# A change to a kernel

A Trainium2 kernel in raw Bass. Each change is traced through the code before it is run; then its result is given, and at the end why.

## The inputs

From the reference program:

~~~python
D_MODEL = 2048
BATCH = 1
SEQ = 512
DEPTH = 1
CHUNK = 64
D_RWKV = D_MODEL // 2
D_HGRN = D_MODEL - D_RWKV
RWKV_HEAD = 64
RWKV_HEADS = D_RWKV // RWKV_HEAD
DECAY_RANK = max(32, int(round(1.8 * D_RWKV ** 0.5 / 32)) * 32)
A_RANK = max(32, int(round(1.8 * D_RWKV ** 0.5 / 32)) * 32)
VRES_RANK = max(32, int(round(1.3 * D_RWKV ** 0.5 / 32)) * 32)
HGRN_EXPAND = 128
HGRN_HEADS = D_HGRN // HGRN_EXPAND
HGRN_HEAD_V = D_HGRN // HGRN_HEADS
RWKV_COLS = 4 * D_RWKV + DECAY_RANK + A_RANK
HGRN_COLS = 4 * D_HGRN
IN_COLS = RWKV_COLS + HGRN_COLS
ALPHA = (2 * DEPTH) ** 0.25
BETA = (8 * DEPTH) ** -0.25
LN_EPS = 1e-5
GN_EPS = 64e-5
RMS_EPS = 1e-5
LB_FLOOR = 1e-30
DEPTH_2 = 2
Q_BLOCK = 128
N_MIXERS = 2
EPS = 1e-6
A_HEADS = 16
A_NOPE = 128
A_ROPE = 64
A_QK = A_NOPE + A_ROPE
A_V = 128
A_Q_LORA = 512
A_KV_LORA = 512
A_WIDTH = A_HEADS * A_V
A_IN = A_Q_LORA + A_KV_LORA + A_ROPE + A_WIDTH
ROPE_THETA = 10000.0
B_HEADS = 8
B_HD = 128
B_V = 2 * B_HD
def setup_inputs(seed=0):
    out = dict(first_inputs(seed))
    for name, value in second_inputs(seed + 1).items():
        if name != "x":
            out[name + "_2"] = value
    return out
def setup_inputs(seed=0):
    import zlib
    import numpy as np
    out = dict(_drawn_inputs(seed))
    spreads = {}
    factors = {'w_decay_up': 8.0,
     'a0': 5.928,
     'k_k': 8.0,
     'k_a': 5.586,
     'ln_x_w': 5.898,
     'ln_x_b': 8.0,
     'g_norm_w': 4.612,
     'a_norm_2': 8.0,
     'a_q_norm_2': 8.0,
     'a_kv_norm_2': 8.0,
     'a_q_gain_2': 8.0,
     'a_k_gain_2': 8.0,
     'b_norm_2': 3.537,
     'b_q_gain_2': 6.818,
     'b_k_gain_2': 6.805,
     'b_lambda_q2_2': 11.087,
     'b_subln_2': 62.168,
     'b_lambda_k1_2': 4.473}
    for name, (base, spread) in spreads.items():
        noise = np.random.default_rng([zlib.crc32(name.encode()), seed]).standard_normal(out[name].shape)
        drawn = base * np.exp(spread * noise) if base else spread * noise
        out[name] = __import__('jax').numpy.asarray(drawn.astype(out[name].dtype))
    for name, factor in factors.items():
        out[name] = (out[name] * factor).astype(out[name].dtype)
    return out
~~~

## The kernel

This version passes the check below. Parts that the changes do not touch are left out, as marked.

~~~python
from contextlib import ExitStack
import numpy as np
import concourse.bass as bass
from concourse import mybir
ACT = mybir.ActivationFunctionType
ALU = mybir.AluOpType
AX = mybir.AxisListType
F32 = mybir.dt.float32
F32R = mybir.dt.float32r
I32 = mybir.dt.int32
P = 128
SEQ = 512
D_MODEL = 2048
KB = D_MODEL // P
TB = SEQ // P
# ... lines 16 to 18 left out
PAIRS = D_RWKV // P
# ... lines 20 to 65 left out
H_LEVELS = (64, 32, 16, 8, 4, 2, 1)
# ... lines 67 to 104 left out
CH_EYE, CH_LEVEL = 0, 2 * P
CH_RESET = CH_LEVEL + P * len(H_LEVELS)
CH_END = CH_RESET + SEQ
class Steps:
    def __init__(self, sem, names):
        self.sem, self.order, self.at = sem, names.split(), 0
        self.n = len(self.order)
        assert len(set(self.order)) == self.n
    def done(self, name, turn=0):
        return turn * self.n + (self.order.index(name) + 2)
# ... lines 115 to 122 left out
    def after(self, turns=1):
        return turns * self.n + 1
T_LORA = 0
T_RWKV = T_LORA + 1
T_HGRN = T_RWKV + 4 * PAIRS
T_OUT1 = T_HGRN + 4 * H_HEADS
# ... lines 129 to 145 left out
def tokens(ap, width):
    return ap.rearrange("p (c t) -> p c t", t=width)
def spread(ap, n, width):
    return ap.unsqueeze(2).to_broadcast([ap.shape[0], n, width])
def repeat(ap, n):
    return ap.unsqueeze(1).to_broadcast([ap.shape[0], n, ap.shape[1]])
# ... lines 152 to 154 left out
def build(nc, io):
    stack = ExitStack()
    with stack:
        sem = lambda name: stack.enter_context(nc.semaphore(name))
        steps_of = {"pe": [], "act": [], "dve": []}
        def steps(name, names):
            steps_of[name.split("_")[-1]].append(sem(name))
            return Steps(steps_of[name.split("_")[-1]][-1], names)
# ... lines 163 to 165 left out
        proj = [stack.enter_context(nc.psum_tensor(f"proj{b}", [P, 512], F32)) for b in range(4)]
# ... lines 167 to 206 left out
        tile_free = sem("tile_free")
# ... lines 208 to 234 left out
        def split_weights(pool):
            def split(s, unit, turn, pieces=PIECES):
# ... lines 237 to 242 left out
                for q in range(pieces):
                    pool.wait_ge(hi_done, PIECES * unit + q + 1)
                    pool.tensor_tensor(part(lo_v, s, q), part(raw_v, s, q), part(hi_v, s, q).bitcast(F32),
                                       ALU.subtract).then_inc(w_split, 1)
# ... lines 247 to 346 left out
        def start_act(act):
# ... lines 348 to 355 left out
            act.activation(half1[:, 0:N1], par1[:, 0:N1], ACT.Copy, scale=0.5).then_inc(S1_ACT.mark("half1"), 1)
            act.wait_ge(S1_DVE.sem, S1_DVE.done("lb_d"))
            act.activation(lbt[:, 16:24], lbt[:, 8:16], ACT.Exp).then_inc(S1_ACT.mark("e_lb"), 1)
            act.wait_ge(S1_DVE.sem, S1_DVE.done("lb_rest"))
            act.activation(lbt[:, 56:64], lbt[:, 40:48], ACT.Ln, scale=2.0 ** 60).then_inc(S1_ACT.mark("l_floor"), 1)
            act.activation(lbs[:, 8:16], lbt[:, 48:56], ACT.Ln).then_inc(S1_ACT.mark("l_rest"), 1)
            stage_end(act, 1, [(S1_ACT.sem, S1_ACT.after())])
        def start_dve(dve):
            for n in range(KB):
                dve.wait_ge(S1_ACT.sem, S1_ACT.done(f"hi{n}"))
                dve.tensor_tensor(x_blocks(1, n), tokens(work[n % 4][:, :], P), x_blocks(0, n).bitcast(F32),
                                  ALU.subtract).then_inc(S1_DVE.mark(f"lo{n}"), 1)
# ... lines 368 to 372 left out
            dve.tensor_tensor(lbt[:, 8:16], logits, lbt[:, 0:8], ALU.subtract).then_inc(S1_DVE.mark("lb_d"), 1)
# ... lines 374 to 378 left out
            dve.tensor_tensor(lbt[:, 0:8], lbt[:, 32:40], lbt[:, 32:40], ALU.subtract).then_inc(S1_DVE.mark("lb"), 1)
# ... lines 380 to 387 left out
            dve.tensor_tensor(lbs[:, 16:24], lbs[:, 8:16], lbs[:, 0:8], ALU.subtract).then_inc(S1_DVE.mark("l_diff"), 1)
            stage_end(dve, 1, [(S1_DVE.sem, S1_DVE.after())])
        RSQRT = "half_bits guess rx rh rw rv ry sx sh out_"
        def rsqrt_steps(dve, steps, turn, scratch, y, w, out, tag=""):
            n = out.shape[1]
            x, h = (scratch[:, k * n:(k + 1) * n] for k in range(2))
            done = lambda ins, name: ins.then_inc(steps.mark(tag + name), 1)
# ... lines 395 to 433 left out
        PR_DVE = steps("prep_dve", "d_k s_k kx d_r s_r a lw kt km L rk Lx ss " + RSQRT + " rsx K kkn kka B ends A R d_v s_v")
# ... lines 435 to 437 left out
        RW_DVE = steps("rw_dve", "bv mB0 mB1 mK0 mK1 tt1 tt2 T1 d_z s_z " +
                       lv("Y{0} X{0} T{0}").replace("Y2", "Y2 zz").replace(f" T{LEVELS[-1]}", "") + " " +
# ... lines 440 to 465 left out
        ends = small[:, 48:56]
# ... lines 467 to 469 left out
        HEADS = (slice(0, 64), slice(64, 128))
# ... lines 471 to 627 left out
        def rwkv_prep_act(act, p):
# ... lines 629 to 631 left out
            act.activation(a_gate, work[1][:, :], ACT.Tanh, bias=h1("a0", p), scale=0.5).then_inc(PR_ACT.mark("ta"), 1)
            act.activation(log_w, work[2][:, :], ACT.Tanh, bias=h1("w0", p), scale=0.5).then_inc(PR_ACT.mark("tw"), 1)
# ... lines 634 to 638 left out
            act.activation(e_inc, log_l, ACT.Exp).then_inc(PR_ACT.mark("einc"), 1)
            act.activation(e_neg, log_l, ACT.Exp, scale=-1.0).then_inc(PR_ACT.mark("eneg"), 1)
            yield
            need(PR_DVE, "Lx")
            act.activation(e_exc, e_exc, ACT.Exp).then_inc(PR_ACT.mark("eexc"), 1)
        def turn_heads(act, dst, bank):
            for q in range(2):
                for h in range(2):
                    ins = act.activation(dst.rearrange("p (b q d) -> p b q d", q=2, d=64)[HEADS[h], :, q],
                                         work[bank][:, :].rearrange("p (b h d) -> p b h d", h=2, d=64)[HEADS[q], :, h],
                                         ACT.Copy)
            return ins
        def rwkv_within_act(act, p):
# ... lines 652 to 656 left out
            act.activation(gate, sh[:, Z_], ACT.Tanh, scale=0.5).then_inc(RW_ACT.mark("tz"), 1)
        def rwkv_chunks_act(act, p, prep):
            need = lambda steps, name: act.wait_ge(steps.sem, steps.done(name, p))
            need(RW_DVE, f"X{LEVELS[-1]}")
            for c in range(1, NC_R - 1):
# ... lines 662 to 665 left out
                act.activation(st_d[:, :], st[:, old], ACT.Copy, scale=ends[:, c:c + 1])\
# ... lines 667 to 676 left out
        def rwkv_dve(dve):
            for j in range(4):
                ins = dve.memset(y[:, j * Y0:j * Y0 + 1], 0.0)
            ins.then_inc(LORA_DVE.mark("zero_y"), 1)
            dve.wait_ge(tile_free, T_LORA + 1)
            dve.wait_ge(LORA_DVE.sem, LORA_DVE.done("zero_y"))
            dve.tensor_tensor(diff, y_prev(0), yt(0), ALU.subtract).then_inc(LORA_DVE.mark("d"), 1)
# ... lines 684 to 694 left out
        def shift(dve, p, j, steps, name):
            dve.wait_ge(tile_free, T_RWKV + 4 * p + j + 1)
            dve.wait_ge(steps.sem, steps.so_far(p))
            dve.tensor_tensor(diff, y_prev(j), yt(j), ALU.subtract).then_inc(steps.mark("d_" + name), 1)
# ... lines 699 to 702 left out
        def rwkv_prep_dve(dve, p):
            need = lambda steps, name: dve.wait_ge(steps.sem, steps.done(name, p))
            chain = lambda: dve.wait_ge(PR_DVE.sem, PR_DVE.so_far(p))
            done = lambda ins, name: ins.then_inc(PR_DVE.mark(name), 1)
# ... lines 707 to 721 left out
            done(dve.tensor_scalar(k_mod, a_gate, 1.0, p1("k_a", p), ALU.subtract, ALU.mult), "kt")
# ... lines 723 to 733 left out
            done(dve.tensor_tensor(e_exc, log_l, log_w, ALU.subtract), "Lx")
# ... lines 735 to 758 left out
            done(dve.tensor_copy(ends, tokens(e_inc, 64)[:, :, 63]), "ends")
            done(dve.scalar_tensor_tensor(ar[:, :, 0, :], tokens(kk, 64), -1.0, tokens(e_exc, 64),
                                          ALU.mult, ALU.mult), "A")
            done(dve.tensor_tensor(ar[:, :, 1, :], tokens(sh[:, R_], 64), tokens(e_inc, 64), ALU.mult), "R")
            yield
            yield from shift(dve, p, V_, PR_DVE, "v")
        def rwkv_within_dve(dve, p):
            need = lambda steps, name: dve.wait_ge(steps.sem, steps.done(name, p))
            chain = lambda: dve.wait_ge(RW_DVE.sem, RW_DVE.so_far(p))
            done = lambda ins, name: ins.then_inc(RW_DVE.mark(name), 1)
# ... lines 769 to 772 left out
            for name, dst, banks in (("B", nb, (3, 1)), ("K", nk, (0, 2))):
                for half in range(2):
                    need(RW_PE, f"A{name}{half}")
                    done(dve.tensor_tensor(dst[:, 4 * half:4 * half + 4],
                                           work[banks[half]][:, :].rearrange("p (c x t) -> p c x t", c=4, x=2),
                                           mask_ar.unsqueeze(1).to_broadcast([P, 4, 2, 64]), ALU.mult),
# ... lines 779 to 788 left out
            for n, m in enumerate(LEVELS):
# ... lines 790 to 805 left out
        def rwkv_chunks_dve(dve, p, prep):
            need = lambda steps, name: dve.wait_ge(steps.sem, steps.done(name, p))
            chain = lambda: dve.wait_ge(RW_DVE.sem, RW_DVE.so_far(p))
            done = lambda ins, name: ins.then_inc(RW_DVE.mark(name), 1)
            need(RW_ACT, "Ks")
            for c in range(NC_R):
# ... lines 812 to 822 left out
                need(RW_PE, f"S{c}")
                new = slice(((c + 1) % 2) * 64, ((c + 1) % 2) * 64 + 64)
                if c == 0:
                    done(dve.tensor_scalar(st[:, new], work[0][:, 128:192], ends[:, 0:1], None, ALU.mult), f"S{c}")
                else:
                    need(RW_ACT, f"Sd{c}")
                    need(RW_PE, f"O{c - 1}")
                    done(dve.scalar_tensor_tensor(st[:, new], work[0][:, 128:192], ends[:, c:c + 1], st_d[:, :],
                                                  ALU.mult, ALU.add), f"S{c}")
                run(prep, PREP_DVE_OPS[c][2])
            run(prep, 1)
            need(RW_PE, f"O{NC_R - 1}")
            chain()
            done(dve.tensor_reduce(small[:, 24:32], tokens(work[3][:, :], 64), AX.X, ALU.add), "gmean")
            chain()
            done(dve.scalar_tensor_tensor(tokens(g_cen, 64), spread(small[:, 24:32], NC_R, 64), -1.0 / 64,
                                          tokens(work[3][:, :], 64), ALU.mult, ALU.add), "gcen")
            need(RW_ACT, "gsq")
            done(dve.tensor_reduce(small[:, 24:32], tokens(g_sq, 64), AX.X, ALU.add), "gvar")
            chain()
            done(dve.tensor_scalar(work[3][:, 0:8], small[:, 24:32], 1.0 / 64, GN_EPS, ALU.mult, ALU.add), "gvar2")
            rsqrt(dve, RW_DVE, p, work[3][:, 0:16], small[:, 24:32], small[:, 40:48], small[:, 32:40], "g_")
            chain()
            done(dve.tensor_tensor(tokens(g_cen, 64), tokens(g_cen, 64), spread(small[:, 32:40], NC_R, 64), ALU.mult),
                 "on")
            run(prep)
            need(RW_ACT, "back")
            done(dve.scalar_tensor_tensor(g_out, g_out, h1("gn_w", p), bonus, ALU.mult, ALU.add), "o1")
            chain()
            done(dve.scalar_tensor_tensor(mix_v[:, bass.ds(p, 1), :].rearrange("p a t -> p (a t)"), g_out, h1("gn_b", p),
                                          gate, ALU.add, ALU.mult), "out")
        class OutStage:
            def __init__(self, tag, number, unit, tile, source, o_hi, o_lo):
                self.number, self.unit, self.tile = number, unit, tile
                self.source, self.o_hi, self.o_lo = source, o_hi, o_lo
                self.hi = steps(f"{tag}_hi_act", " ".join(f"hi{k}" for k in range(KB)))
                self.lo = steps(f"{tag}_lo_dve", " ".join(f"lo{k}" for k in range(KB)))
                self.sum = sem(f"{tag}_sum")
        def out_half(pe, st_, i, j, h):
            unit, tile = st_.unit + 8 * i + 4 * h + j, st_.tile + 4 * i + j
            pe.wait_ge(w_split, PIECES * (unit + 1))
            if h == 0:
                pe.wait_ge(tile_free, tile - 3)
            s = (st_.unit + j) % SLOTS
            for k in range(UNIT_KB):
                b = h * UNIT_KB + k
                pe.wait_ge(st_.lo.sem, st_.lo.done(f"lo{b}"))
                mm = multiply(pe, proj[j % 4][:, :], hi_v[:, s, k], lo_v[:, s, k],
                              st_.o_hi[b], st_.o_lo[b], b == 0, b == KB - 1)
                if k == UNIT_KB - 1:
                    mm.then_inc(w_used, 1)
                yield
        def out_first_halves(pe, st_):
            for j in range(4):
                yield from out_half(pe, st_, 0, j, 0)
        def out_last_unit(st_, i, j):
            return st_.unit + 8 * i + 4 + j
        def out_weights(sp, st_, w):
            with sp.Fori(0, KB // 4) as i:
                for h in range(2):
                    for j in range(4):
                        slot = (st_.unit + j) % SLOTS
                        load_unit(sp, st_.unit + 8 * i + 4 * h + j, slot,
                                  [(raw_v[:, slot, 4 * q:4 * q + 4],
                                    w[k:k + 512, bass.ds((4 * i + j) * P, P)].rearrange("(k p) c -> p k c", p=P))
                                   for q, k in ((0, 1024 * h), (1, 1024 * h + 512))])
        def out_split_act(act, st_, blocks):
            for k in blocks:
                act.activation(st_.o_hi[k], st_.source[:, k], ACT.Copy).then_inc(st_.hi.mark(f"hi{k}"), 1)
        def out_split_dve(dve, st_, blocks):
            for k in blocks:
                dve.wait_ge(st_.hi.sem, st_.hi.done(f"hi{k}"))
                dve.tensor_tensor(st_.o_lo[k], st_.source[:, k], st_.o_hi[k].bitcast(F32),
                                  ALU.subtract).then_inc(st_.lo.mark(f"lo{k}"), 1)
        FIRST, LAST = range(UNIT_KB), range(UNIT_KB, KB)
        def flat(ap):
            return ap.rearrange("p a t -> p (a t)")
        o_hi4 = tokens(nc.alloc_sbuf_tensor_at("o_hi4", [P, KB * SEQ], F32R, offset=stage_start)[:, :], SEQ)
        o_lo4 = tokens(nc.alloc_sbuf_tensor_at("o_lo4", [P, KB * SEQ], F32R, offset=o_start)[:, :], SEQ)
        OUT1 = OutStage("out1", 4, U_OUT1, T_OUT1, mix_v, *([v[:, b] for b in range(KB)] for v in (o_hi4, o_lo4)))
# ... lines 903 to 910 stand in the diff
            hg_steps.append(f"Q{m} K{m}")
            hg_steps.append("att" if n == 0 else "m{0} a{0}".format(H_LEVELS[n - 1]))
        hg_steps.append("m1 a1 S1 S2 S3 ms " + RSQRT + " o1 out")
        HG_DVE = steps("hg_dve", " ".join(hg_steps))
        hgrn_consts = sem("hgrn_consts")
        a3 = Arena(nc, stage_start + 4 * UNIT_KB * SEQ, nc.sbuf_usable_end)
        c_hgrn = a3.take("c_hgrn", CH_END)
        hy = a3.take("hy", 4 * SEQ)
        hyt = tokens(hy[:, :], SEQ)
        sig = a3.take("sig", 2 * SEQ)
        ht = [a3.take(f"hg_tmp{n}", SEQ) for n in range(10)]
        de = [a3.take(f"decay{n}", SEQ) for n in range(2)]
        qe = [a3.take(f"q_level{n}", SEQ // 2) for n in range(2)]
        ke = [a3.take(f"k_level{n}", SEQ // 2) for n in range(2)]
        masked = a3.take("masked", SEQ // 2)
        att = a3.take("att", SEQ)
        i_t = a3.take("i_tok", SEQ)
        kd_t = a3.take("kd_tok", SEQ)
        hst = a3.take("h_state", 2 * P)
        h_small = a3.take("h_small", 3 * 4)
        HQ, HZ, HF, HI = range(4)
        def in_pairs(v):
            return v.rearrange("p (g q t) -> p g q t", q=2, t=P)
        def straight_and_back(v):
            v = in_pairs(v)
            return v[:, :, 0], v[:, :, 1, ::-1]
        def blocks(v, m, h):
            return v.rearrange("p g (x h m) -> p g x h m", h=2, m=m)[:, :, :, h]
        HGRN_COL = (0, 3 * D_HGRN, D_HGRN, 2 * D_HGRN)
        def hgrn_project(pe, h):
            for j in range(4):
                yield from project(pe, U_HGRN + 8 * h + 2 * j, T_HGRN + 4 * h + j, j, U_HGRN + 2 * j)
        def hgrn_pe(pe):
            part = hgrn_project(pe, 1)
            for parts in hgrn_mix_pe(pe, 0, 14):
                run(part, 2 * parts)
            run(part)
            with pe.Fori(2, H_HEADS) as i:
                part = hgrn_project(pe, i)
                for parts in hgrn_mix_pe(pe, i - 1):
                    run(part, 2 * parts)
                run(part)
            part = out_first_halves(pe, OUT1)
            for parts in hgrn_mix_pe(pe, H_HEADS - 1):
                run(part, 2 * parts)
            run(part)
            stage_end(pe, 3, [(HG_PE.sem, HG_PE.after(H_HEADS))])
        def hgrn_mix_pe(pe, h, before=12):
            need = lambda steps, name: pe.wait_ge(steps.sem, steps.done(name, h))
            yield 2
            pe.wait_ge(HG_DVE.sem, HG_DVE.after(h))
            pe.wait_ge(tile_free, T_HGRN + 4 * h + HI + 1)
            for name, src, bank in (("it", hyt[:, HI], 1), ("kd", ht[9][:, :], 2)):
                if name == "kd":
                    yield before - 2
                    need(HG_DVE, "kd")
                for c in range(TB):
                    mm = pe.transpose(work[bank][:, c * P:(c + 1) * P], src[:, c * P:(c + 1) * P], ident)
                mm.then_inc(HG_PE.mark(name), 1)
            for c in range(TB):
                cs = slice(c * P, (c + 1) * P)
                mm = pe.matmul(work[3][:, cs], ht[2][:, cs], sig[:, cs], start=True, stop=True)
            mm.then_inc(HG_PE.mark("diag"), 1)
            for n, m in enumerate(H_LEVELS):
                yield 2
                need(HG_DVE, f"K{m}")
                if n == 0:
                    need(HG_ACT, "kd")
                if n == 1:
                    need(HG_DVE, "att")
                if n >= 2:
                    need(HG_DVE, f"m{H_LEVELS[n - 2]}")
                for g in range(TB // 2):
                    gs = slice(g * P, (g + 1) * P)
                    mm = pe.matmul(work[2 + n % 2][:, gs], ke[n % 2][:, gs], qe[n % 2][:, gs], start=True, stop=True)
                mm.then_inc(HG_PE.mark(f"L{m}"), 1)
            for c in range(TB - 1):
                cs = slice(c * P, (c + 1) * P)
                mm = pe.matmul(work[1][:, cs], kd_t[:, cs], i_t[:, cs], start=True, stop=True)
            mm.then_inc(HG_PE.mark("KV"), 1)
            yield 2
            need(HG_DVE, "a1")
            for c in range(TB):
                cs = slice(c * P, (c + 1) * P)
                if c:
                    need(HG_DVE, f"S{c}")
                    pe.matmul(work[0][:, cs], hst[:, (c % 2) * P:(c % 2) * P + P], ht[5][:, cs],
                              start=True, stop=False)
                pe.matmul(work[0][:, cs], i_t[:, cs], att[:, cs], start=(c == 0), stop=True)\
                  .then_inc(HG_PE.mark(f"O{c}"), 1)
            yield 1
            need(HG_ACT, "osq")
            for b in range(TB):
                mm = pe.matmul(work[2][:, b:b + 1], ht[8][:, b * P:(b + 1) * P], ones[:, 0:1], start=True, stop=True)
            mm.then_inc(HG_PE.mark("ss"), 1)
            yield 2
            need(HG_DVE, "out_")
            for b in range(TB):
                mm = pe.transpose(work[3][:, b * P:(b + 1) * P], h_small[:, 4 + b:5 + b].to_broadcast([P, P]), ident)
            mm.then_inc(HG_PE.mark("inv"), 1)
        def hgrn_act(act):
            act.preload_act_table_set("natural_log_exp_and_others")
            act.dma_start(c_hgrn[:, :], io["c_hgrn"]).then_inc(hgrn_consts, 16)
            def take_tiles(h):
                for j in range(4):
                    tile_done(act, U_HGRN + 8 * h + 2 * j + 1)
                    if j == HI:
                        for q, out in enumerate(straight_and_back(hyt[:, j])):
                            ins = act.activation(out, in_pairs(proj[j][:, :])[:, :, q], ACT.Copy)
                    else:
                        ins = act.activation(hyt[:, j], proj[j][:, :], ACT.Copy)
                    ins.then_inc(tile_free, 1)
            take_tiles(0)
            with act.Fori(1, H_HEADS) as i:
                hgrn_mix_act(act, i - 1)
                take_tiles(i)
            hgrn_mix_act(act, H_HEADS - 1)
            OUT1.hi.marked_in_loop(UNIT_KB)
            stage_end(act, 3, [(HG_ACT.sem, HG_ACT.after(H_HEADS))])
        def hgrn_mix_act(act, h):
            need = lambda steps, name: act.wait_ge(steps.sem, steps.done(name, h))
            chain = lambda: act.wait_ge(HG_ACT.sem, HG_ACT.so_far(h))
            step = lambda name, out, in_, func, **kw: act.activation(out, in_, func, **kw)\
# ... lines 1034 to 1062 stand in the diff
            step("ekd", t[7], t[7], ACT.Exp)
            for n, m in enumerate(H_LEVELS):
                need(HG_DVE, f"D{m}")
                d_even, d_odd = halves(de[n % 2][:, :], m)
                e_even, e_odd = halves(work[n % 2][:, :], m)
                act.activation(e_odd, d_odd, ACT.Exp)
                step(f"E{m}", e_even, d_even, ACT.Exp, scale=-1.0)
                if n == 0:
                    need(HG_PE, "kd")
                    step("kd", kd_t[:, :], work[2][:, :], ACT.Copy)
            need(HG_PE, "O3")
            step("o", t[7], work[0][:, :], ACT.Copy)
            chain()
            step("osq", t[8], t[7], ACT.Square)
        def hgrn_dve(dve):
            dve.wait_ge(hgrn_consts, 16)
            with dve.Fori(0, H_HEADS) as h:
                hgrn_mix_dve(dve, h)
            OUT1.lo.marked_in_loop(UNIT_KB)
            stage_end(dve, 3, [(HG_DVE.sem, HG_DVE.after(H_HEADS))])
        def hgrn_mix_dve(dve, h):
            need = lambda steps, name: dve.wait_ge(steps.sem, steps.done(name, h))
            chain = lambda: dve.wait_ge(HG_DVE.sem, HG_DVE.so_far(h))
# ... lines 1086 to 1120 stand in the diff
                chain()
                done(dve.tensor_tensor(tokens(de[n % 2][:, :], 2 * m), b,
                                       b[:, :, m - 1:m].to_broadcast([P, SEQ // (2 * m), 2 * m]), ALU.subtract), f"D{m}")
            def add_level(n):
                m = H_LEVELS[n]
                need(HG_PE, f"L{m}")
                chain()
                done(dve.tensor_tensor(tokens(masked[:, :], P), tokens(work[2 + n % 2][:, 0:SEQ // 2], P),
                                       repeat(c_hgrn[:, CH_LEVEL + P * n:CH_LEVEL + P * (n + 1)], TB // 2), ALU.mult),
                     f"m{m}")
                _, odd = halves(att[:, :], m)
                chain()
                done(dve.tensor_tensor(odd, odd, masked[:, :].rearrange("p (x m) -> p x m", m=m), ALU.add), f"a{m}")
            differences(0)
            for n, m in enumerate(H_LEVELS):
                if n + 1 < len(H_LEVELS):
                    differences(n + 1)
                need(HG_ACT, f"E{m}")
                if n >= 2:
                    need(HG_PE, f"L{H_LEVELS[n - 2]}")
                e_odd = halves(work[n % 2][:, :], m)[1]
                q_odd = halves(sig[:, 0:SEQ], m)[1]
                done(dve.tensor_tensor(qe[n % 2][:, :].rearrange("p (x m) -> p x m", m=m), q_odd, e_odd, ALU.mult),
                     f"Q{m}")
                for q, e in enumerate(straight_and_back(work[n % 2][:, :])):
                    ins = dve.tensor_tensor(blocks(tokens(ke[n % 2][:, :], P), m, q), blocks(in_pairs(t[2])[:, :, q], m, q),
                                            blocks(e, m, q), ALU.mult)
                done(ins, f"K{m}")
                if n == 0:
                    need(HG_PE, "diag")
                    done(dve.tensor_tensor(tokens(att[:, :], 2 * P), tokens(work[3][:, :], 2 * P),
                                           repeat(c_hgrn[:, CH_EYE:CH_EYE + 2 * P], TB // 2), ALU.mult), "att")
                else:
                    add_level(n - 1)
            add_level(len(H_LEVELS) - 1)
            need(HG_PE, "KV")
            for c in range(1, TB):
                new = hst[:, (c % 2) * P:(c % 2) * P + P]
                kv = work[1][:, (c - 1) * P:c * P]
                if c == 1:
                    done(dve.tensor_copy(new, kv), "S1")
                else:
                    chain()
                    if c == 3:
                        need(HG_PE, "O1")
                    done(dve.scalar_tensor_tensor(new, hst[:, ((c - 1) % 2) * P:((c - 1) % 2) * P + P],
                                                  t[6][:, c * P - 1:c * P], kv, ALU.mult, ALU.add), f"S{c}")
            need(HG_PE, "ss")
            done(dve.tensor_scalar(work[2][:, 16:20], work[2][:, 0:4], 1.0 / P, RMS_EPS, ALU.mult, ALU.add), "ms")
            rsqrt(dve, HG_DVE, h, work[2][:, 16:24], h_small[:, 0:4], h_small[:, 8:12], h_small[:, 4:8])
            need(HG_PE, "inv")
            done(dve.tensor_tensor(t[9], t[7], work[3][:, :], ALU.mult), "o1")
            chain()
            done(dve.scalar_tensor_tensor(mix_v[:, bass.ds(PAIRS + h, 1), :].rearrange("p a t -> p (a t)"), t[9],
                                          p1("g_norm", h), sig[:, SEQ:2 * SEQ], ALU.mult, ALU.mult), "out")
        def token_sums(pe, bank, block, column):
            for b in range(TB):
                mm = pe.matmul(bank[:, bass.ds(column(b), 1)], block[:, b * P:(b + 1) * P], ones[:, 0:1],
                               start=True, stop=True)
            return mm
        STRIP = 32
        def strip(bank, row):
            return bank[row * STRIP:(row + 1) * STRIP, :]
        def row_sums(pe, bank, row, block, left=None, first=True, last=True):
            left = ones[:, 0:STRIP] if left is None else left
            return pe.matmul(strip(bank, row), left, block, start=first, stop=last)
        def rows_by_token(pe, bank, rows):
            pe.sem_inc(pe_waited, 1)
            for b in range(TB):
                mm = pe.transpose(bank[:, b * P:(b + 1) * P], rows[:, b * P:(b + 1) * P], ident)
            return mm
        def rows_in(bank, x, n):
            return bank[:, :].rearrange("p (b r z) -> p r b z", r=4, z=STRIP)[:, x:x + n, :, 0]
        def token_values(pe, bank, values):
            for b in range(TB):
                mm = pe.transpose(bank[:, b * P:(b + 1) * P], values[:, b:b + 1].to_broadcast([P, P]), ident)
            return mm
        a4 = Arena(nc, stage_start, nc.sbuf_usable_end)
        assert a4.at == OUT1.o_hi_at
        a4.at += 4 * KB * SEQ
# ... lines 1201 to 1240 left out
        def out1_dve(dve):
# ... lines 1242 to 1246 left out
            def add_tile(i, j):
# ... lines 1248 to 1260 left out
                dve.tensor_tensor(d4[:, :], res[:, c], work[1][:, :], ALU.subtract).then_inc(d_made, 1)
# ... lines 1262 to 1302 left out
        POS = steps("pos_dve", "pos chunk chunk2 ccol ccol2 mk0 mk1 mk2 mk3 ang t n r1 r2 r3 r4 clip "
# ... lines 1304 to 1310 left out
        MLA_BANK = lambda j: (j + 1) % 4
# ... lines 1312 to 1360 left out
        def lat_act(act):
            pos = io["positions_2"]
            act.dma_start(pos_i[:, :], pos.to_broadcast([P, SEQ])).then_inc(pos_loaded, 16)
            act.dma_start(pos_col_i[:, :], pos.rearrange("a (b t) -> t (a b)", t=P), allow_slow_non_contiguous=True)\
               .then_inc(pos_loaded, 16)
            for k in range(KB):
                act.wait_ge(LN_DVE.sem, LN_DVE.done(f"n{k}"))
                act.activation(mix_v[:, k], mix_v[:, k], ACT.Identity, bias=p2("ln_b", k)).then_inc(LN_ACT.mark(f"h{k}"), 1)
                act.wait_ge(LN_ACT.sem, LN_ACT.done(f"h{k}"))
                act.activation(xh[k], mix_v[:, k], ACT.Copy, scale=p2("a_norm", k)).then_inc(LN_ACT.mark(f"hi{k}"), 1)
# ... lines 1371 to 1376 left out
            def gate_tanhs(i):
                for j in range(4):
                    act.wait_ge(tile_free, T_GATE + 4 * i + j + 1)
                    act.activation(g_tanh[j % 2][:, :], g_raw[j % 2][:, :], ACT.Tanh, scale=0.5).then_inc(gate_tanh, 1)
            gate_tanhs(0)
            act.wait_ge(POS.sem, POS.done("clip"))
# ... lines 1383 to 1408 left out
        def lat_dve(dve):
            chain = lambda: dve.wait_ge(LN_DVE.sem, LN_DVE.so_far())
            done = lambda ins, name: ins.then_inc(LN_DVE.mark(name), 1)
# ... lines 1412 to 1417 left out
            done(dve.scalar_tensor_tensor(n_small[:, 32:36], ed2, LN_EPS, n_small[:, 16:20], ALU.add, ALU.subtract), "var")
# ... lines 1419 to 1424 left out
            def low(k):
                dve.wait_ge(LN_ACT.sem, LN_ACT.done(f"hi{k}"))
                done(dve.scalar_tensor_tensor(xl[k], mix_v[:, k], p2("a_norm", k), xh[k].bitcast(F32),
                                              ALU.mult, ALU.subtract), f"lo{k}")
            for k in range(KB):
                done(dve.tensor_tensor(mix_v[:, k], res[:, k], work[2][:, :], ALU.subtract), f"c{k}")
# ... lines 1431 to 1455 left out
            done = lambda ins, name: ins.then_inc(POS.mark(name), 1)
# ... lines 1457 to 1469 left out
            def reduce(out, names):
                for k, (name, part) in enumerate(zip(names, TWO_PI_PARTS)):
# ... lines 1472 to 1474 left out
            ts("n", n, n, MAGIC, None, ALU.subtract)
            reduce(sin[:, :], ("r1", "r2", "r3", "r4"))
            ts("clip", sin[:, :], sin[:, :], 3.1415925, -3.1415925, ALU.min, ALU.max)
            ts("t2", n, ang, float(0.5 / np.pi), 0.25, ALU.mult, ALU.add)
            ts("n2", n, n, MAGIC, MAGIC, ALU.add, ALU.subtract)
# ... lines 1480 to 1543 left out
        def latent_norm(dve, x, name):
            chain = lambda: dve.wait_ge(LN2_DVE.sem, LN2_DVE.so_far())
            done = lambda ins, step: ins.then_inc(LN2_DVE.mark(step), 1)
# ... lines 1547 to 1559 left out
        def latent_low(dve, k):
            dve.wait_ge(LN2_ACT.sem, LN2_ACT.done(f"hi{k}"))
            dve.tensor_tensor(lat_lo[:, k], normed(k), lat_hi[:, k].bitcast(F32), ALU.subtract)\
# ... lines 1563 to 1585 left out
        MA_DVE = steps("mla_dve", "qc qs qrr ms msk " + RSQRT + " lq0 k0 kr0 lqr0 lk0 lkr0 k1 kr1 " +
                       piped("sc{0} nb{0}", "rec{0} p{0}", "g{0}", (1, 0, 2))
                       .replace("nb0", "nb0 lq1").replace("nb1", "nb1 lk1").replace("nb2", "nb2 lqr1").replace("nb3", "nb3 lkr1"))
# ... lines 1589 to 1603 left out
        kr_hi = [a6.over(f"mla_k_rope_hi{h}", at, SEQ, F32R)[:, :] for h, at in enumerate((r_all_at, lat_sq_at))]
# ... lines 1605 to 1634 left out
        def mla_project(pe, i):
            unit, tile = U_MLA + 4 * i, T_MLA + 7 * i
            for j in range(7):
# ... lines 1638 to 1640 left out
                for n, k in enumerate(BLOCKS_OF[j]):
# ... lines 1642 to 1761 left out
        def mla_heads_act(act, p, split=lambda blocks: None):
# ... lines 1763 to 1791 left out
            for k in pipe:
                if k < HB:
                    need(MA_DVE, f"nb{k}")
                    act.activation(m_e[k % 2][:, :], m_sc[k % 2][:, :], ACT.Exp, bias=m_row[:, 2 + k % 2:3 + k % 2],
                                   scale=m_small[:, k:k + 1], accum_out=m_row[:, 4 + k % 2:5 + k % 2])\
# ... lines 1797 to 1813 left out
        def take_tile(dve, p, j):
# ... lines 1815 to 1821 left out
            if j == 2:
                dve.wait_ge(MA_ACT.sem, MA_ACT.done("sq2", p))
                ins = dve.tensor_scalar(dst, proj[MLA_BANK(j)][:, :], p2("q_rope"), None, ALU.mult)
            else:
                ins = dve.tensor_copy(dst, proj[MLA_BANK(j)][:, :])
            ins.then_inc(tile_free, 1)
# ... lines 1828 to 1830 left out
        def mla_heads_dve(dve, p, take_next, split=lambda blocks: None):
            need = lambda steps, name: dve.wait_ge(steps.sem, steps.done(name, p))
            chain = lambda: dve.wait_ge(MA_DVE.sem, MA_DVE.so_far(p))
            done = lambda ins, name: ins.then_inc(MA_DVE.mark(name), 1)
# ... lines 1835 to 1852 left out
            def low(out, x, high, name):
                need(MA_ACT, "h" + name)
                done(dve.tensor_tensor(out, x, high.bitcast(F32), ALU.subtract), "l" + name)
# ... lines 1856 to 1950 left out
        def norm_b_high(act, blocks):
            for k in blocks:
                act.activation(xh[k], mix_v[:, k], ACT.Copy, scale=p2("b_norm", k)).then_inc(NB_ACT.mark(f"hi{k}"), 1)
        def norm_b_low(dve, blocks):
            for k in blocks:
                dve.wait_ge(NB_ACT.sem, NB_ACT.done(f"hi{k}"))
                dve.scalar_tensor_tensor(xl[k], mix_v[:, k], p2("b_norm", k), xh[k].bitcast(F32),
                                         ALU.mult, ALU.subtract).then_inc(NB_DVE.mark(f"lo{k}"), 1)
# ... lines 1959 to 1981 left out
        dq_lo, dk_lo = ([a11.over(f"diff_{x}_lo{c}", dq_at + 4 * SEQ * (2 * n + c), SEQ, F32R) for c in range(2)]
                        for n, x in enumerate("qk"))
# ... lines 1984 to 2015 left out
        DP_DVE = steps("dist_dve", "l1 l2 qk sub pos chunk chunkf col colc colcf " +
# ... lines 2017 to 2021 left out
        DI_ACT = steps("diff_act", "sq0 sq1 sq2 sq3 rows vt0 vt1 hq0 hq1 t0 hk0 hk1 t1 " + dpiped("ea{0} eb{0}", "pT{0}", "o{0}") + " osq0 osq1")
# ... lines 2023 to 2035 left out
        def diff_pe(pe):
# ... lines 2037 to 2047 left out
            pe.wait_ge(DP_DVE.sem, DP_DVE.done("l2"))
# ... lines 2049 to 2086 left out
        def diff_heads_pe(pe, p):
            need = lambda steps, name: pe.wait_ge(steps.sem, steps.done(name, p))
            for k in dpipe:
                if k < TB:
                    qs = slice(k * P, (k + 1) * P)
                    for c, x in enumerate("ab"):
# ... lines 2093 to 2128 left out
        def diff_act(act):
            pos = io["positions_2"]
            act.dma_start(d_pos_i[:, :], pos.to_broadcast([P, SEQ])).then_inc(dpos_loaded, 16)
# ... lines 2132 to 2136 left out
            for b in range(TB):
                act.activation(dist[:, b], d_pos[:, :], ACT.Abs, bias=d_col[:, b:b + 1]).then_inc(DP_ACT.mark(f"d{b}"), 1)
            act.wait_ge(DP_PE.sem, DP_PE.done("lam"))
            act.activation(lam[:, 2:4], work[2][:, 0:2], ACT.Exp).then_inc(DP_ACT.mark("lexp"), 1)
# ... lines 2141 to 2148 left out
        def diff_heads_act(act, p, before_scores=lambda: None):
            need = lambda steps, name: act.wait_ge(steps.sem, steps.done(name, p))
            act.wait_ge(DI_DVE.sem, DI_DVE.after(p))
            for j, x in enumerate((d_q[0], d_q[1], d_k[0], d_k[1])):
# ... lines 2153 to 2162 left out
            def gate_tanh_of(x):
                act.wait_ge(tile_free, T_DIFF + 8 * p + 7 + x)
                act.activation(d_gt[:, :], d_gr[:, :], ACT.Tanh, scale=0.5).then_inc(DI_ACT.mark(f"t{x}"), 1)
# ... lines 2166 to 2171 left out
            for k in dpipe:
                if k < TB:
                    for c, x in enumerate("ab"):
# ... lines 2175 to 2177 left out
                        act.activation(d_e[c][:, :], d_sc[c][:, :], ACT.Exp, bias=d_row[:, 2 + c:3 + c],
                                       scale=d_small[:, 4 * c + k:4 * c + k + 1], accum_out=d_row[:, 4 + c:5 + c])\
# ... lines 2180 to 2190 left out
            for x in range(2):
                act.activation(d_sq[x][:, :], d_v[:, x * SEQ:(x + 1) * SEQ], ACT.Square).then_inc(DI_ACT.mark(f"osq{x}"), 1)
        def diff_dve(dve):
# ... lines 2194 to 2196 left out
            done = lambda ins, name: ins.then_inc(DP_DVE.mark(name), 1)
# ... lines 2198 to 2222 left out
            done(dve.tensor_tensor(lam[:, 4:5], lam[:, 2:3], lam[:, 3:4], ALU.subtract), "lam")
# ... lines 2224 to 2231 left out
        def diff_heads_dve(dve, p, before_scores=lambda: None):
            need = lambda steps, name: dve.wait_ge(steps.sem, steps.done(name, p))
            chain = lambda: dve.wait_ge(DI_DVE.sem, DI_DVE.so_far(p))
            done = lambda ins, name: ins.then_inc(DI_DVE.mark(name), 1)
# ... lines 2236 to 2246 left out
            for j, dst in enumerate((d_q[0][:, :], d_q[1][:, :], d_k[0][:, :], d_k[1][:, :], d_v[:, 0:SEQ],
# ... lines 2248 to 2258 left out
            def low(c, out, x, high, name):
                need(DI_ACT, f"h{name}{c}")
                done(dve.tensor_tensor(out[c][:, :], x[c][:, :], high[c][:, :].bitcast(F32), ALU.subtract), f"l{name}{c}")
# ... lines 2262 to 2272 left out
            for k in dpipe:
                if 1 <= k <= TB:
                    need(DI_ACT, f"eb{k - 1}")
# ... lines 2276 to 2284 left out
                    done(dve.scalar_tensor_tensor(d_p[:, :], d_e[0][:, :], d_row[:, 6:7], d_e[1][:, :],
                                                  ALU.mult, ALU.subtract), f"p{k - 1}")
                if k < TB:
                    for c, x in enumerate("ab"):
# ... lines 2289 to 2295 left out
                        done(dve.tensor_reduce(d_row[:, c:c + 1], d_sc[c][:, :], AX.X, ALU.max), f"mx{x}{k}")
# ... lines 2297 to 2421 left out
def kernel(**inputs):
# ... lines 2423 to 2426 left out
    for name, table in zip(("c_common", "c_rwkv", "c_hgrn"), constants()):
# ... lines 2428 to 2433 left out
~~~

## The check

Each version is built for the chip and then run in the instruction-level simulator with its race detector on. The run must end, and the outputs must be finite and agree with the reference within bounds. A version can fail by a data race, a semaphore race, a deadlock, NaN or inf, wrong values, a read of memory that it has not written, or a refusal by the build. The simulator fills memory that was never written with NaN and refuses most reads of bytes that still belong to an earlier tile.

## Change 1, to the kernel above

~~~diff
--- before.py
+++ after.py
@@ -903,8 +903,8 @@
         OUT1.o_hi_at = stage_start
         hl = lambda text: " ".join(text.format(m) for m in H_LEVELS)
         HG_PE = steps("hg_pe", "it kd diag " + hl("L{0}") + " KV O0 O1 O2 O3 ss inv")
-        HG_ACT = steps("hg_act", "e l s af ef lf it k dd e2 l2 eb ekd " + hl("E{0}").replace("E64", "E64 kd") + " o osq")
-        hg_steps = ["clip qz ls lsn mx lf b qh dl kd D64"]
+        HG_ACT = steps("hg_act", "af ef lf dd e2 l2 e l s k it eb ekd " + hl("E{0}").replace("E64", "E64 kd") + " o osq")
+        hg_steps = ["ls lsn clip mx lf b dl qz kd qh D64"]
         for n, m in enumerate(H_LEVELS):
             if n + 1 < len(H_LEVELS):
                 hg_steps.append(f"D{H_LEVELS[n + 1]}")
@@ -1034,29 +1034,30 @@
                 .then_inc(HG_ACT.mark(name), 1)
             t = [x[:, :] for x in ht]
             lb_col = lambda n: lbs[:, bass.ds(8 * n + h, 1)]
+            act.wait_ge(tile_free, T_HGRN + 4 * h + HF + 1)
+            step("af", t[0], hyt[:, HF], ACT.Abs)
+            chain()
+            step("ef", t[0], t[0], ACT.Exp, scale=-1.0)
+            chain()
+            step("lf", t[0], t[0], ACT.Ln, bias=1.0)
             act.activation(flat(o_hi4[:, bass.ds(h, 1), :]), flat(mix_v[:, bass.ds(h, 1), :]), ACT.Copy)\
                .then_inc(OUT1.hi.sem, 1)
+            need(HG_DVE, "ls")
+            step("dd", t[3], t[1], ACT.Abs, bias=lb_col(2))
+            chain()
+            step("e2", t[3], t[3], ACT.Exp, scale=-1.0)
+            chain()
+            step("l2", t[3], t[3], ACT.Ln, bias=1.0)
             need(HG_DVE, "clip")
             step("e", sig[:, :], sig[:, :], ACT.Exp, scale=-1.0)
             chain()
             step("l", sig[:, :], sig[:, :], ACT.Ln, bias=1.0)
             chain()
             step("s", sig[:, :], sig[:, :], ACT.Exp, scale=-1.0)
-            act.wait_ge(tile_free, T_HGRN + 4 * h + HF + 1)
-            step("af", t[0], hyt[:, HF], ACT.Abs)
-            chain()
-            step("ef", t[0], t[0], ACT.Exp, scale=-1.0)
-            chain()
-            step("lf", t[0], t[0], ACT.Ln, bias=1.0)
+            need(HG_DVE, "lsn")
+            step("k", t[2], t[2], ACT.Exp, bias=lb_col(1))
             need(HG_PE, "it")
             step("it", i_t[:, :], work[1][:, :], ACT.Copy)
-            need(HG_DVE, "lsn")
-            step("k", t[2], t[2], ACT.Exp, bias=lb_col(1))
-            step("dd", t[3], t[1], ACT.Abs, bias=lb_col(2))
-            chain()
-            step("e2", t[3], t[3], ACT.Exp, scale=-1.0)
-            chain()
-            step("l2", t[3], t[3], ACT.Ln, bias=1.0)
             need(HG_DVE, "b")
             step("eb", t[6], t[4], ACT.Exp)
             need(HG_DVE, "dl")
@@ -1086,35 +1087,36 @@
             done = lambda ins, name: ins.then_inc(HG_DVE.mark(name), 1)
             t = [x[:, :] for x in ht]
             lb_col = lambda n: lbs[:, bass.ds(8 * n + h, 1)]
+            need(HG_ACT, "lf")
+            chain()
+            done(dve.scalar_tensor_tensor(t[1], hyt[:, HF], 0.0, t[0], ALU.min, ALU.subtract), "ls")
+            chain()
+            for q, out in enumerate(straight_and_back(t[2])):
+                ins = dve.tensor_tensor(out, in_pairs(t[1])[:, :, q], in_pairs(hyt[:, HF])[:, :, q], ALU.subtract)
+            done(ins, "lsn")
             dve.wait_ge(tile_free, T_HGRN + 4 * h + 2)
-            chain()
             done(dve.tensor_scalar(sig[:, :], hy[:, 0:2 * SEQ], -40.0, None, ALU.max), "clip")
             dve.wait_ge(OUT1.hi.sem, h + 2)
             part = lambda v: flat(v[:, bass.ds(h, 1), :])
             dve.tensor_tensor(part(o_lo4), part(mix_v), part(o_hi4).bitcast(F32), ALU.subtract).then_inc(OUT1.lo.sem, 1)
+            need(HG_ACT, "dd")
+            dve.wait_ge(HG_DVE.sem, HG_DVE.done("lsn", h))
+            done(dve.tensor_scalar(t[1], t[1], lb_col(1), lb_col(0), ALU.add, ALU.max), "mx")
+            need(HG_ACT, "l2")
+            chain()
+            done(dve.tensor_tensor(t[1], t[1], t[3], ALU.add), "lf")
+            chain()
+            done(dve.tensor_tensor_scan(t[4], c_hgrn[:, CH_RESET:CH_RESET + SEQ], t[1], 0.0, ALU.mult, ALU.add), "b")
+            ends = tokens(t[4], P)[:, :, P - 1:P].to_broadcast([P, TB, P])
+            done(dve.tensor_tensor(tokens(t[7], P), ends, tokens(t[4], P), ALU.subtract), "dl")
             need(HG_ACT, "s")
             done(dve.tensor_tensor(sig[:, :], sig[:, :], hy[:, 0:2 * SEQ], ALU.mult), "qz")
-            need(HG_ACT, "lf")
-            done(dve.scalar_tensor_tensor(t[1], hyt[:, HF], 0.0, t[0], ALU.min, ALU.subtract), "ls")
-            chain()
-            for q, out in enumerate(straight_and_back(t[2])):
-                ins = dve.tensor_tensor(out, in_pairs(t[1])[:, :, q], in_pairs(hyt[:, HF])[:, :, q], ALU.subtract)
-            done(ins, "lsn")
-            need(HG_ACT, "dd")
-            done(dve.tensor_scalar(t[1], t[1], lb_col(1), lb_col(0), ALU.add, ALU.max), "mx")
-            need(HG_ACT, "l2")
-            chain()
-            done(dve.tensor_tensor(t[1], t[1], t[3], ALU.add), "lf")
-            chain()
-            done(dve.tensor_tensor_scan(t[4], c_hgrn[:, CH_RESET:CH_RESET + SEQ], t[1], 0.0, ALU.mult, ALU.add), "b")
-            need(HG_ACT, "eb")
-            done(dve.tensor_tensor(t[5], sig[:, 0:SEQ], t[6], ALU.mult), "qh")
-            ends = tokens(t[4], P)[:, :, P - 1:P].to_broadcast([P, TB, P])
-            done(dve.tensor_tensor(tokens(t[7], P), ends, tokens(t[4], P), ALU.subtract), "dl")
             need(HG_ACT, "ekd")
             for q, left in enumerate(straight_and_back(t[7])):
                 ins = dve.tensor_tensor(in_pairs(t[9])[:, :, q], in_pairs(t[2])[:, :, q], left, ALU.mult)
             done(ins, "kd")
+            chain()
+            done(dve.tensor_tensor(t[5], sig[:, 0:SEQ], t[6], ALU.mult), "qh")
             def differences(n):
                 m = H_LEVELS[n]
                 b = tokens(t[4], 2 * m)
~~~

### Trace

1. The diff in order.
   - `HG_ACT` names: `af ef lf dd e2 l2` move ahead of `e l s`, and `k` ahead of `it`. Semaphore `hg_act`.
   - `hg_steps` head: becomes `ls lsn clip mx lf b dl qz kd qh D64`. Semaphore `hg_dve`.
   - `hgrn_mix_act`: the chains on `t[0]` and `t[3]` come before the `sig` chain. `dd` now waits for `ls`, and `k` waits for `lsn` and runs before `it` (`work[1]` to `i_t`).
   - `hgrn_mix_dve`: `ls`/`lsn` go first, then `clip`, the `o_lo4` split, `mx`, `lf`, `b`, `dl`, `qz`, `kd`, `qh`. `need(HG_ACT, "eb")` disappears, a wait on `lsn` is added before `mx`, and a `chain()` before `qh`.

2. Do the name lists match the issue order? ACT code issues af, ef, lf, dd, e2, l2, e, l, s, k, it, eb, ekd, the same as the list. DVE code issues ls, lsn, clip, mx, lf, b, dl, qz, kd, qh, D64, also the same. `done` gives turn*n + index + 2, so at h=0 `lf` on ACT is 4, `dd` is 5, `s` is 10 and `ekd` is 14. On DVE, `ls` is 2, `lsn` 3, `clip` 4, `b` 7, `dl` 8. The counts hold.

3. Can ACT overwrite `t[0]` while DVE still reads the previous turn's? `af` at h=1 now waits only for tile_free T_HGRN+4+3. ACT earlier passed `need(HG_PE, "O3")` of turn 0. PE issued O0 to O3 after `need(HG_DVE, "a1")`, which lies beyond `ls` and `lf` of turn 0. Readers of `t[0]`, `t[3]` and `hyt` are finished. The same holds at h=7, and at h=0 there is no earlier turn.

4. Does DVE reach `hyt[:, HF]` too early, since `ls` precedes its `tile_free` wait? `need(HG_ACT, "lf")` follows `ef` and `af`, and `af` waited for the HF tile. That orders the copy before `ls`. `lsn` has a `chain()`.

5. Is `sig` safe at `clip`? The chain before `ls` waits for h*n+1, which includes `out` of the previous turn, the last reader of `sig[:, SEQ:2 * SEQ]`. PE's `diag` read was awaited by DVE in that turn. `tile_free` +2 covers HQ and HZ.

6. Could the engines wait in a cycle? ACT: af, ef, lf, `o_hi4`, then waits `ls`. DVE: waits `lf`, does ls, lsn, clip, waits `hi.sem` h+2, then waits `dd`. ACT's `dd` needs only `ls`. ACT then needs `clip`, `lsn`, PE `it`, `b`, `dl`. PE `it` needs only `HG_DVE.after(h)` and HI. DVE needs `l2` before `b` and `s` before `qz`, both of which ACT can reach. No cycle.

7. `t[1]`: `dd` reads it after `ls`; `mx` rewrites it after `dd` and `lsn`, so both readers are done. `lf` chains, and `b` chains before scanning `t[1]`.

8. `t[4]`: the scan is `tensor_tensor_scan(t[4], ...)` marked "b". The next DVE instruction is `tensor_tensor(tokens(t[7], P), ends, tokens(t[4], P), ALU.subtract)` marked "dl", with only the Python line `ends = ...` between. Does some wait order them? Before the change, `need(HG_ACT, "eb")` stood after the scan, and ACT's `eb` waited for `b`, so the scan was complete. That wait is gone and no `chain()` replaces it. At h=0 a wait for 7 would be required; the last one issued, the chain before the scan, asks for 6. The Trainium skill's Vector engine page says DRAIN does not make a same-engine read-after-write safe, and a following op can see the writer's last columns stale. `dl` reads all 512 columns of `t[4]`, including the freshest, 511, through `ends`. This pair is unordered on every turn, h=0 to 7.

9. The rest of DVE: `qz` waits `s`. `kd` waits `ekd`, which follows `k`, `eb` and ACT's wait for `dl`. `qh` chains after `qz` and takes `t[6]` from `eb`, which precedes `ekd`. `D64` has its own `chain()`. PE's diag follows `kd` and therefore `qz`. These close.

10. Weighing: the moved waits, counts and buffer reuse hold. The one fault is the scan's write of `t[4]` against `dl`'s immediate read, with no semaphore between. It is present on every schedule and is met at turn 0, before any output is compared. The forecast is that the race detector reports this pair; stale values in `t[7]` would only be a later consequence.

Verdict before the run: it fails with a data race (chance of passing: 4 in 100).

### Result

The version failed with a data race.

~~~text
RaceCondition: Single-core race (core 0)
READ(hg_tmp4_113) without proper synchronization with prior op WRITE(hg_tmp4_113) which is DVE instruction #823, but this READ is only synchronized with DVE instructions through #822.
Prior Instruction I-15047 : DVE TensorScalarPtr wait:S[hg_dve]>=R[DVE_tmp_15044] out=[dt.float32@hg_tmp4_113_set:[[512, 128], [1, 512]]] in=[dt.float32@c_hgrn_106_set+1152:[[1664, 128], [1, 512]], 0, dt.float32@hg_tmp1_110_set:[[512, 128], [1, 512]]] op0=AluOpType.mult reverse0=False op1=AluOpType.add reverse1=False apply_transpose=False is_tensor_scalar_addr=False is_scalar_tensor_tensor=True is_tensor_tensor_scan=True negate_second_output=False  update:S[hg_dve]++1
Current Instruction I-15048 : DVE TensorTensor out=[dt.float32@hg_tmp7_116_set:[[512, 128], [1, 512]]] in=[dt.float32@hg_tmp4_113_set+127:[[512, 128], [128, 4], [0, 128]], dt.float32@hg_tmp4_113_set:[[512, 128], [1, 512]]] op=AluOpType.subtract  update:S[hg_dve]++1
~~~

## Trying a fix

Step 8 found it: hg_tmp4_113 is t[4], DVE instruction #823 (I-15047) is the scan marked "b", and I-15048 is "dl", synchronized only through #822. A repair must make "dl" wait for "b"; the other printed pairs in the moved block already have their waits.

~~~diff
--- before.py
+++ after.py
@@ -1109,4 +1109,5 @@
             done(dve.tensor_tensor_scan(t[4], c_hgrn[:, CH_RESET:CH_RESET + SEQ], t[1], 0.0, ALU.mult, ALU.add), "b")
             ends = tokens(t[4], P)[:, :, P - 1:P].to_broadcast([P, TB, P])
+            chain()
             done(dve.tensor_tensor(tokens(t[7], P), ends, tokens(t[4], P), ALU.subtract), "dl")
             need(HG_ACT, "s")
~~~

The new chain() waits on hg_dve for the count that "b" itself supplies, 7 at turn 0, so "dl" reads a finished t[4] on every turn. It adds no increment and waits on nothing from ACT or PE, so counts and deadlock freedom stand. The remaining risk is a second race hidden by the first, in the reuse of sig, t[0] or t[7] across turns; the printed waits cover those. Chance of passing: 93 in 100.

The patched version passed the check.

The pass confirms that the missing wait between "b" and "dl" was the only fault that this check finds; the patched version was not run on a chip. The patch cures the fault: the added wait asks for the scan's own count and no more. All of the reorder stays; only back-to-back issue of scan and "dl" is given up. Restoring `need(HG_ACT, "eb")` before "dl" would also order them, but would tie "dl" to ACT's `sig` chain again.

## Why change 1 failed

Before the change, `need(HG_ACT, "eb")` stood between the scan and "dl", and ACT's "eb" had itself waited for "b". The deciding rule is from the Trainium skill's "VectorE: DVE Perf Modes": DRAIN does not make a same-engine read-after-write safe. A chip would be exposed as well; that page's measurements are for other instructions, and this pair was not run on one.

The trace in hindsight. The forecast was right, and step 8 decided it: values 7 and 6, column 511 and the lost "eb" wait all recount correctly. The `so_far` body is left out, but the message agrees with the value read into it.

Step 6 overstates one line: "PE `it` needs only `HG_DVE.after(h)` and HI". `hgrn_mix_pe` first does `yield 2`, so PE also issues projection work, or OUT1 first halves for the last head, before "it". The `project` body is left out, so that part of the step rested on unseen lines. The pass of the patched version, which differs by one `chain()`, settles the doubts about cycles, counts and buffer reuse in steps 2 to 7 and 9 for the simulator.

To carry over. When a reorder removes a wait on another engine, check whether that engine's step had itself waited for this engine's latest write; if so, the wait also ordered a same-engine read-after-write, which needs another wait that covers it, or an explicit drain, once it is gone.
